# A change to a kernel

A Trainium2 kernel in raw Bass. Each change is traced through the code before it is run; then its result is given, and at the end why.

## The inputs

From the reference program:

~~~python
D_MODEL = 1024
BATCH = 1
SEQ = 256
DEPTH = 2
N_MIXERS = 3
BLOCK = 128
RMS_EPS = 1e-6
SWA_HEADS = 16
SWA_KV_HEADS = 2
SWA_HEAD_DIM = 64
SWA_WINDOW = 128
REL_BUCKETS = 32
REL_MAX_DIST = 128
SB_HEADS = 16
SB_HEAD_DIM = 64
MLA_HEADS = 16
MLA_NOPE_DIM = 64
MLA_ROPE_DIM = 32
MLA_V_DIM = 64
MLA_Q_RANK = 384
MLA_KV_RANK = 256
ROPE_THETA = 10000.0
FFN_DIM = 2816
N_EXPERTS = 8
TOP_K = 2
EXPERT_DIM = 3584
kernel_name = 'hybrid_swa_stickbreak_mla_moe_trunk'
_drawn_inputs = setup_inputs
def setup_inputs(seed: int = 0) -> dict:
    key = jax.random.key(seed)
    ks = jax.random.split(key, 24)
    f32 = jnp.float32
    nA, nB, nC = _n_layers_of(0), _n_layers_of(1), _n_layers_of(2)
    n_dense, n_moe = len(range(0, DEPTH, 2)), len(range(1, DEPTH, 2))
    def w(k, shape, fan_in):
        return jax.random.normal(k, shape, f32) * (fan_in ** -0.5)
    def gain(k, shape):
        return 1.0 + 0.02 * jax.random.normal(k, shape, f32)
    qkv_a = (SWA_HEADS + 2 * SWA_KV_HEADS) * SWA_HEAD_DIM
    mla_down = MLA_Q_RANK + MLA_KV_RANK + MLA_ROPE_DIM
    return {
        'x': jax.random.normal(ks[0], (BATCH, SEQ, D_MODEL), f32),
        'rel_bias': 0.5 * jax.random.normal(ks[1], (REL_BUCKETS, SWA_HEADS), f32),
        'attn_norm': gain(ks[2], (DEPTH, D_MODEL)),
        'ffn_norm': gain(ks[3], (DEPTH, D_MODEL)),
        'final_norm': gain(ks[4], (D_MODEL,)),
        'swa_w_qkv': w(ks[5], (nA, D_MODEL, qkv_a), D_MODEL),
        'swa_b_qkv': 0.02 * jax.random.normal(ks[6], (nA, qkv_a), f32),
        'swa_sinks': 0.5 * jax.random.normal(ks[7], (nA, SWA_HEADS), f32),
        'swa_w_o': w(ks[8], (nA, SWA_HEADS * SWA_HEAD_DIM, D_MODEL), SWA_HEADS * SWA_HEAD_DIM),
        'sb_w_qkv': w(ks[9], (nB, D_MODEL, 3 * SB_HEADS * SB_HEAD_DIM), D_MODEL),
        'sb_w_o': w(ks[10], (nB, SB_HEADS * SB_HEAD_DIM, D_MODEL), SB_HEADS * SB_HEAD_DIM),
        'mla_w_down': w(ks[11], (nC, D_MODEL, mla_down), D_MODEL),
        'mla_q_norm': gain(ks[12], (nC, MLA_Q_RANK)),
        'mla_w_uq': w(ks[13], (nC, MLA_Q_RANK, MLA_HEADS * (MLA_NOPE_DIM + MLA_ROPE_DIM)), MLA_Q_RANK),
        'mla_kv_norm': gain(ks[14], (nC, MLA_KV_RANK)),
        'mla_w_ukv': w(ks[15], (nC, MLA_KV_RANK, MLA_HEADS * (MLA_NOPE_DIM + MLA_V_DIM)), MLA_KV_RANK),
        'mla_w_o': w(ks[16], (nC, MLA_HEADS * MLA_V_DIM, D_MODEL), MLA_HEADS * MLA_V_DIM),
        'ffn_w_gate': w(ks[17], (n_dense, D_MODEL, FFN_DIM), D_MODEL),
        'ffn_w_up': w(ks[18], (n_dense, D_MODEL, FFN_DIM), D_MODEL),
        'ffn_w_down': w(ks[19], (n_dense, FFN_DIM, D_MODEL), FFN_DIM),
        'moe_router': w(ks[20], (n_moe, D_MODEL, N_EXPERTS), D_MODEL),
        'moe_w_gate': w(ks[21], (n_moe, N_EXPERTS, D_MODEL, EXPERT_DIM), D_MODEL),
        'moe_w_up': w(ks[22], (n_moe, N_EXPERTS, D_MODEL, EXPERT_DIM), D_MODEL),
        'moe_w_down': w(ks[23], (n_moe, N_EXPERTS, EXPERT_DIM, D_MODEL), EXPERT_DIM),
    }
def setup_inputs(seed=0):
    import zlib
    import numpy as np
    out = dict(_drawn_inputs(seed))
    spreads = {}
    factors = {'final_norm': 2.872, 'swa_sinks': 5.349}
    for name, (base, spread) in spreads.items():
        noise = np.random.default_rng([zlib.crc32(name.encode()), seed]).standard_normal(out[name].shape)
        drawn = base * np.exp(spread * noise) if base else spread * noise
        out[name] = __import__('jax').numpy.asarray(drawn.astype(out[name].dtype))
    for name, factor in factors.items():
        out[name] = (out[name] * factor).astype(out[name].dtype)
    return out
~~~

## The kernel

This version passes the check below. Parts that the changes do not touch are left out, as marked.

~~~python
from contextlib import ExitStack
import numpy as np
import concourse.bass as bass
from concourse import mybir
F32 = mybir.dt.float32
F32R = mybir.dt.float32r
I32 = mybir.dt.int32
ALU = mybir.AluOpType
ACT = mybir.ActivationFunctionType
AX = mybir.AxisListType
P = 128
SEQ, D = 256, 1024
TB = SEQ // P
DT = D // P
HALF = 512
DH = D // HALF
# ... lines 17 to 20 left out
GROUP = 4
# ... lines 22 to 24 left out
E, EDIM = 8, 3584
BT = HALF // P
QUAD = 32
GROUPS = P // QUAD
CHUNKS = 3
CAP = CHUNKS * QUAD
SPAN = EDIM // GROUPS
PART = SPAN // 2
SPAN_TILES = SPAN // P
OUT = D // GROUPS
# ... lines 35 to 41 stand in the diff
SUMS = 16 * CHUNKS
SUM_STARTS = 16 * (TB + 1)
EPS = 1e-6
SCALE = HD ** -0.5
MASKED = -1e30
SOFT_TOP = 30.0
# ... lines 48 to 50 left out
HALF_T = DT // 2
RAW = 7
SPLIT = 3
FFN_BLOCKS = -(-FFN_TILES // BT)
# ... lines 55 to 64 left out
def unit_ends():
    ends, at = [], {}
    def add(name, *keys):
# ... lines 68 to 96 left out
C_IDENT, C_TRI, C_BEFORE, C_FLIP, C_IOTA = 0, P, 2 * P, 3 * P, 4 * P
# ... lines 98 to 128 left out
class Uses:
    def __init__(self):
        self.at, self.fills, self.frees, self.next = {}, [0] * 8, [0] * 8, 0
    def use(self, key, bank=None, counted=True):
        if bank is None:
            bank = self.next
# ... lines 135 to 139 left out
def plan():
# ... lines 141 to 152 left out
        for half in range(2):
            u.use(("s1", g, half), banks[half])
        for half in range(2):
            u.use(("s0", g, half), banks[2 + half])
    def swa_transposes(g, banks):
        for t, bank in enumerate(banks):
# ... lines 159 to 169 left out
    for tb, bank in enumerate((4, 5)):
        u.use(("wo0", 0, tb), bank)
    u.use(("oT0", 1), 6)
    for tb, bank in enumerate((2, 7)):
# ... lines 174 to 179 left out
        for j, bank in enumerate(banks):
# ... lines 181 to 198 left out
    for j, bank in ((2, 6), (3, 2)):
# ... lines 200 to 206 left out
        for half in range(2):
# ... lines 208 to 224 left out
    for kind in ("g", "u", "hidT"):
        for b in range(2 * CHUNKS):
# ... lines 227 to 231 left out
    u.use(("gather", 0), 1)
    u.use(("gather", 1), 3)
# ... lines 234 to 237 left out
IN_LOOP = {"g", "u", "y", "next", "gather", "hidT"}
def looped(key):
    return (key if isinstance(key, str) else key[0]) in IN_LOOP
class Steps:
    def __init__(self, engine, sem):
        self.engine, self.sem, self.n, self.i, self.each = engine, sem, 0, None, 0
    def mark(self, instruction):
        instruction.then_inc(self.sem, 1)
        self.n += 1
    def settle(self):
# ... lines 248 to 253 stand in the diff
    ctx = ExitStack()
    with ctx:
        def sb(name, shape, dt=F32):
            return ctx.enter_context(nc.sbuf_tensor(name, shape, dt))
        def sem(name):
            return ctx.enter_context(nc.semaphore(name))
        unit_size = HALF_T * HALF
        raw_area = sb("raw_area", [P, RAW * unit_size])
        x = sb("x", [P, TB, D])
        h = sb("h", [P, TB, D])
        qT = sb("qT", [P, FT, SEQ])
        kv_area = sb("kv_area", [P, 4096])
        work = sb("work", [P, 4608])
# ... lines 267 to 270 left out
        first_columns = sb("first_columns", [P, 2 * DT])
        columns = sb("columns", [P, OTHERS])
        first_biases = sb("first_biases", [P, 2])
        gain_row = sb("gain_row", [P, D])
# ... lines 275 to 303 left out
        slot_sum = sb("slot_sum", [P, CHUNKS, 3])
        slot_spare = sb("slot_spare", [P, CHUNKS])
        slot_row = [sb(f"slot_row{c}", [P, 1], I32) for c in range(CHUNKS)]
        slot_token = sb("slot_token", [P, CHUNKS])
# ... lines 308 to 323 left out
        slots = [area[:, n * SLOT:(n + 1) * SLOT] for area in (raw_area, late_area) for n in range(SLOTS // 2)]
# ... lines 325 to 328 left out
        ident = ident_tile[:, :]
        tri = consts[:, C_TRI:C_TRI + P]
        before = consts[:, C_BEFORE:C_BEFORE + P]
        flip = consts[:, C_FLIP:C_FLIP + P]
        iota = consts[:, C_IOTA:C_IOTA + SEQ]
# ... lines 334 to 339 left out
        gains = [c for n in range(2) for c in (first_columns[:, n * DT:(n + 1) * DT],
                                               columns[:, QKV_TILES + n * DT:QKV_TILES + (n + 1) * DT])]
        spread = gain_row[:, 0:SEQ]
        diagonal = gain_row[:, HALF:HALF + SEQ].rearrange("p (t s) -> p t s", t=TB)
        kv_rows = work[:, HALF:2 * HALF].rearrange("p (t n) -> p t n", t=TB)
        bias_rows = work[0:H, 0:2 * WINDOW]
        w0 = 3 * P * GROUP
        score = [area.rearrange("p (a k) -> p a k", a=GROUP) for area in
                 (h[:, :, :].rearrange("p t d -> p (t d)")[:, 0:w0], work[:, 0:w0], work[:, w0:2 * w0])]
        probs = work[:, 2 * w0:3 * w0]
# ... lines 350 to 355 left out
        soft = [pair(work, 4 + n) for n in range(2)]
        stick = ([pair(h[:, :, :].rearrange("p t d -> p (t d)"), n) for n in range(2)] + [pair(work, n) for n in range(4)]
                 + soft)
        fail_high = [pair(hid, 2 * n) for n in range(2)]
        fail_low = [pair(hid, 2 * n + 1) for n in range(2)]
        f_silu = work[:, 0:2 * HALF]
        f_prod = work[:, 2 * HALF:4 * HALF]
        f_gate = work[:, 4 * HALF:6 * HALF]
# ... lines 364 to 370 stand in the diff
        x_gained = [work[:, w0 + n * HALF:w0 + (n + 1) * HALF] for n in range(TB)]
        w0 = (SLOTS // 2) * SLOT
        gathered = late_area[:, w0:w0 + DT * CAP].rearrange("p (t s) -> p t s", t=DT)
        w0 = split_size + input_size
        hidden_turned = late_area[:, w0:w0 + CHUNKS * SPAN].rearrange("p (s c k) -> p s c k", s=SPAN_TILES, c=CHUNKS)
        y_sb = qT[:, 0:CHUNKS, 0:OUT]
        h_rows = kv_area[0:CAP, 0:D]
        quad_logits = kv_area[:, D:D + SEQ]
        place_back = kv_area[:, D:D + CHUNKS * SEQ].rearrange("p (c s) -> p c s", c=CHUNKS)
        slot_rows = consts[:, C_SLOT:C_SLOT + CHUNKS]
        minus_slot_rows = consts[:, C_SLOT + CHUNKS:C_SLOT + 2 * CHUNKS]
        bank = ctx.enter_context(nc.psum_tensor("bank", [P, 8, HALF], F32))
        bias_dram = nc.dram_tensor("bias_dram", [H, 2 * WINDOW], F32)
        h_dram = nc.dram_tensor("h_dram", [SEQ, D], F32)
        sum_dram = nc.dram_tensor("sum_dram", [(SEQ + CAP) * GROUPS, OUT], F32)
        def sum_rows(r0, r1):
            return sum_dram[r0 * GROUPS:r1 * GROUPS, :].rearrange("(r q) n -> r (q n)", q=GROUPS)
        load_full = [sem(f"load_full{n}") for n in range(SLOTS)]
        loads_used = sem("loads_used")
        scattered = sem("scattered")
        x_added = sem("x_added")
        place_back_ready = sem("place_back_ready")
# ... lines 393 to 474 left out
        def freed(ins, key):
            ins.then_inc(psum_free[USES[key][0]], 1)
        def taken(eng, key, i=None):
            b, _, n = USES[key]
            eng.wait_ge(psum_free[b], i * FREES[b] + (n + 1) if looped(key) else n + 1)
# ... lines 480 to 501 left out
        def make_high_halves(act, n):
            r, c = n % RAW, narrow.get(n, HALF)
            act.wait_ge(raw_full[r], 16)
            for part, signal in ((0, half_high), (1, high_done)):
                tiles = slice(part * HALF_T // 2, (part + 1) * HALF_T // 2)
                nc.scalar.copy(high[n % SPLIT][:, tiles, 0:c], raw[r][:, tiles, 0:c]).then_inc(signal, 1)
        def make_low_halves(dve, n, halves):
            r, c = n % RAW, narrow.get(n, HALF)
            for part, made, signal in ((0, half_high, half_low), (1, high_done, low_done)):
                dve.wait_ge(made, halves if part == 0 else n + 1)
                tiles = slice(part * HALF_T // 2, (part + 1) * HALF_T // 2)
                nc.vector.tensor_tensor(low[n % SPLIT][:, tiles, 0:c], raw[r][:, tiles, 0:c],
                                        high[n % SPLIT][:, tiles, 0:c].bitcast(F32), ALU.subtract).then_inc(signal, 1)
# ... lines 515 to 519 left out
        def make_low_half(dve, n, part):
            dve.wait_ge(high_done, n + 1)
            tiles = slice(part * HALF_T // 2, (part + 1) * HALF_T // 2)
            ins = nc.vector.tensor_tensor(low[n % SPLIT][:, tiles, :], raw[n % RAW][:, tiles, :],
                                          high[n % SPLIT][:, tiles, :].bitcast(F32), ALU.subtract)
            if part == 1:
# ... lines 526 to 530 left out
        def by_tiles(slot):
            return slot[:, :, :].rearrange("p t (c n) -> p (t c) n", c=2)
        def by_rows(slot):
            return slot[:, :, :].rearrange("p (t c) n -> p t (c n)", c=DH)
        def probabilities(engine, g):
            s = score[g % 3]
            for tb, c0, c1 in ((1, 0, 2 * P), (0, 2 * P, 3 * P)):
                inv = inverse[:, g % 3, tb, :].unsqueeze(2).to_broadcast([P, GROUP, c1 - c0])
# ... lines 539 to 548 stand in the diff
        @block.sync
        def _(sp):
            for tb in range(TB):
                sp.dma_start(x[:, tb, :], a["x"][0, tb * P:(tb + 1) * P, :]).then_inc(x_loaded[tb], 16)
            def load(n, dst, src):
                if n >= RAW:
                    sp.wait_ge(low_done, n - RAW + 1)
                sp.dma_start(dst, src).then_inc(raw_full[n % RAW], 16)
            def row_half(n, w, k, c0, c1):
                r0 = k * HALF_T * P
                load(n, raw[n % RAW][:, :, 0:c1 - c0],
                     w[r0:r0 + HALF_T * P, c0:c1].rearrange("(t p) n -> p t n", p=P))
            def columns(n, w, c0, c1):
                for k in range(2):
                    row_half(n + k, w, k, c0, c1)
            def deep_half(n, w, lo):
                load(n, by_tiles(raw[n % RAW]), w[:, lo:lo + SEQ].rearrange("(t p) n -> p t n", p=P))
            def deep_columns(n, w, c0):
                for c in range(2):
                    deep_half(n + c, w, c0 + c * SEQ)
            def quarters(n, w, c0):
                for k in range(2):
                    for dh in range(DH):
                        m, r0, lo = n + DH * k + dh, k * HALF_T * P, c0 + dh * HALF
# ... lines 573 to 581 left out
            sp.dma_start(consts[:, P:C_COLS], a["consts"][:, P:C_COLS]).then_inc(consts_loaded, 16)
            deep_half(AT["q0"] + 2, w, HALF)
            sp.wait_ge(rows_stored, 16)
            sp.dma_start(hankel,
                         bass.AP(bias_dram, 1, [[1, P], [2 * WINDOW, H], [1, WINDOW]])).then_inc(hankel_loaded, 16)
# ... lines 587 to 597 left out
            quarters(AT["v1"], a["sb_w_qkv"][0], 2 * D)
            quarters(AT["wo1"], a["sb_w_o"][0], 0)
            def slot_clear(m):
                if m < SLOTS // 2:
                    last = -(-(m + 1) * SLOT // unit_size)
                    sp.wait_ge(low_done, N_MOE - RAW + last)
                else:
                    full(sp, ("wo1", 0 if m == SLOTS // 2 else DH - 1, TB - 1))
            def expert_loads(e, i):
                for m in range(LOADS):
                    if m >= SLOTS:
                        load_used(sp, m - SLOTS, 0 if i is None else i)
                    elif i is None:
# ... lines 611 to 626 stand in the diff
            sp.wait_ge(items_ready, 1)
            items = sp.value_load(n_items[0:1, 0:1], min_val=E, max_val=PASSES * E)
            with sp.If(items > E):
                with sp.Fori(E, items, E) as before_pass:
                    with sp.Fori(0, E) as e:
                        expert_loads(e, before_pass + e)
            sp.wait_ge(summed, (items - 1) * SUMS + SUM_STARTS)
            for tb in range(TB):
                sp.dma_start(x[:, tb, :], sum_rows(tb * P, (tb + 1) * P)).then_inc(x_back, 16)
            for tb in range(TB):
                for dh in range(DH):
                    if dh == 0:
                        sp.wait_ge(h_ready, TB * DH * (len(NORMS) - 1 - LATE) + tb + 1)
                    else:
                        sp.wait_ge(half_scaled, tb + 1)
                    cols = slice(dh * HALF, (dh + 1) * HALF)
                    sp.dma_start(a["out"][0, tb * P:(tb + 1) * P, cols], h[:, tb, cols]).then_inc(stored, 16)
            sp.wait_ge(stored, 16 * TB * DH)
        @block.gpsimd
        def _(pool):
# ... lines 647 to 669 left out
            taken(pool, "columns")
# ... lines 671 to 673 left out
            pool.dma_start(router[:, :, 0:E], a["moe_router"][0].rearrange("(t p) e -> p t e", p=P)).then_inc(router_loaded, 16)
            pool.wait_ge(router_loaded, 16)
            nc.gpsimd.tensor_tensor(router[:, :, 0:E], router[:, :, 0:E],
                                    gains[3].unsqueeze(2).to_broadcast([P, DT, E]), ALU.mult).then_inc(router_ready, 1)
# ... lines 678 to 683 left out
            for tb in range(TB):
                pool.wait_ge(h_ready, (tb + 1) * DH)
                rows = slice(tb * P, (tb + 1) * P)
                pool.dma_start(h_dram[rows, :], h[:, tb, :]).then_inc(h_stored, 16)
                pool.dma_start(sum_rows(tb * P, (tb + 1) * P), x[:, tb, :]).then_inc(summed, 16)
            pool.dma_start(sum_rows(SEQ, SEQ + CAP), x[0:CAP, 0, :]).then_inc(summed, 16)
# ... lines 690 to 700 stand in the diff
                    if c != 1:
                        taken(pool, ("y", c // 2), i)
                    pool.sem_inc(pool_steps, 1)
# ... lines 704 to 709 stand in the diff
        @block.scalar
        def _(act):
            def load_gain(k):
                name, layer = NORMS[k]
                row = a[name].rearrange("(o d) -> o d", o=1) if layer is None else a[name][layer:layer + 1]
                if k > LATE:
                    act.wait_ge(h_ready, TB * DH * (k - LATE))
                act.dma_start(gain_row[:, :], row.to_broadcast([P, D])).then_inc(gain_loaded, 16)
# ... lines 718 to 720 left out
            steps = Steps(act, act_steps)
            def added(name):
                return lambda tb, dh: taken(act, (name, dh, tb))
# ... lines 724 to 855 left out
            for kind, b in block_order(FFN_BLOCKS):
                if kind == "gate" and whole_depth(("ffn", kind, b)):
                    for c in range(2):
# ... lines 859 to 861 left out
                        nc.scalar.activation(f_silu[:, cols], f_gate[:, cols], ACT.Silu).then_inc(silu_done, 1)
                    continue
                split_to(end(("ffn", kind, b)) + (1 if (kind, b) == ("down", FFN_BLOCKS - 1) else SPLIT - 1))
                if kind == "gate":
                    for c in range(2 if b < FFN_BLOCKS - 1 else 1):
                        taken(act, ("fg", b, c))
                        cols = slice(c * HALF, (c + 1) * HALF)
                        nc.scalar.activation(f_silu[:, cols], f_gate[:, cols], ACT.Silu).then_inc(silu_done, 1)
# ... lines 870 to 915 left out
            def routed_part(j):
                b = full(act, ("xT", j))
                freed(nc.scalar.copy(routed[:, 2 * j:2 * j + 2, :].rearrange("p t s -> p (t s)"), b), ("xT", j))
            norm(3, added("wo1"), lambda: routed_part(1))
            routed_part(3)
            nc.scalar.preload_act_table(ACT.Exp)
            load_gain(4)
            act.wait_ge(gap_ready, 1)
            nc.scalar.activation(picks[:, 5, :], picks[:, 4, :], ACT.Exp).then_inc(gap_exp, 1)
            nc.scalar.preload_act_table(ACT.Silu)
# ... lines 926 to 941 stand in the diff
                p = full(act, ("y", 1), i)
                freed(nc.scalar.copy(y_sb[:, 2, :], p[:, 0:OUT]), ("y", 1))
# ... lines 944 to 952 stand in the diff
                act.wait_ge(x_added, n + 1)
                squares(n // DH, n % DH)
            act.wait_ge(total_sq_ready, TB * (k + 1))
            nc.scalar.activation(root[:, :], total_sq[:, :], ACT.Sqrt, scale=1.0 / D, bias=eps[:, :]).then_inc(root_ready, TB)
            act.wait_ge(rstd_ready, 1)
            for tb in range(TB):
                act.wait_ge(half_gained[tb], 1)
                nc.scalar.mul(h[:, tb, HALF:D], x_gained[tb], rstd[:, k, tb:tb + 1]).then_inc(half_scaled, 1)
        @block.vector
        def _(dve):
            V = nc.vector
            steps = Steps(dve, dve_steps)
# ... lines 965 to 969 left out
            def add_to_x(key, tb, dh, i=None, scale=None):
                b = full(dve, key, i)
                part = x[:, tb, dh * HALF:(dh + 1) * HALF]
                if scale is None:
                    ins = V.tensor_tensor(part, part, b, ALU.add)
# ... lines 975 to 981 left out
            def norm(k, name=None, unit=None):
                def inverse_root(tb, sums):
                    dve.wait_ge(sumsq_ready, sums)
                    V.tensor_tensor(total_sq[:, tb:tb + 1], sumsq[:, tb, 0:1], sumsq[:, tb, 1:2],
                                    ALU.add).then_inc(total_sq_ready, 1)
                    dve.wait_ge(root_ready, TB * k + tb + 1)
                    steps.mark(V.reciprocal(rstd[:, k, tb:tb + 1], root[:, tb:tb + 1]))
                def scaled(tb, halves=range(DH)):
                    for dh in halves:
                        cols = slice(dh * HALF, (dh + 1) * HALF)
                        V.scalar_tensor_tensor(h[:, tb, cols], x[:, tb, cols], rstd[:, k, tb:tb + 1], gain_row[:, cols],
                                               ALU.mult, ALU.mult).then_inc(h_ready, 1)
# ... lines 994 to 1017 left out
            def input_part_low(name, j):
                inputs[0] += 1
                dve.wait_ge(input_high_ready, inputs[0])
                part = slice(2 * j, 2 * j + 2)
# ... lines 1022 to 1032 left out
            def row_scales(k, unit=None):
                dve.wait_ge(sumsq_ready, TB * DH * (k + 1))
                V.tensor_tensor(total_sq[:, :], sumsq[:, :, 0], sumsq[:, :, 1], ALU.add).then_inc(total_sq_ready, TB)
# ... lines 1036 to 1040 left out
                V.tensor_tensor(diagonal, ident.unsqueeze(1).to_broadcast([P, TB, P]),
                                rstd[:, k, :].unsqueeze(2).to_broadcast([P, TB, P]), ALU.mult).then_inc(diagonal_ready, 1)
# ... lines 1043 to 1048 left out
            def late_norm(k, name, unit, early, scales=(None, None)):
                def add(dh, tb):
# ... lines 1051 to 1093 left out
            V.tensor_scalar(minus_sinks[:, :].rearrange("p (g f j) -> p g f j", g=H // GROUP, f=2),
                            sinks[:, :].rearrange("p (g j f) -> p g f j", g=H // GROUP, f=2),
                            -1.0, None, ALU.mult).then_inc(minus_sinks_ready, 1)
            spread_scales(0)
            b = full(dve, "columns")
            V.tensor_scalar(first_biases[:, :], b[:, 0:2], SCALE, None, ALU.mult).then_inc(first_biases_ready, 1)
# ... lines 1100 to 1110 left out
            def biased(g):
# ... lines 1112 to 1114 left out
                for kind, c0, c1 in (("s1", 0, 2 * P), ("s0", 2 * P, 3 * P)):
                    for half in range(2):
                        first = GROUP * g + half
# ... lines 1118 to 1145 left out
            V.tensor_tensor(qT[:, 0:2, :], b.rearrange("p (t s) -> p t s", t=2), by_token(spread),
                            ALU.mult).then_inc(first_queries_ready, 1)
# ... lines 1148 to 1188 left out
            for kind, b in block_order(FFN_BLOCKS):
                if whole_depth(("ffn", kind, b)):
                    for c in range(2):
                        cols = slice(c * HALF, (c + 1) * HALF)
                        n = AT[("ffn", kind, b)] + c
                        if kind == "gate":
                            halves_added(("fg", b, c), n, f_gate[:, cols])
                            gate = f_gate[:, cols].rearrange("p (t s) -> p t s", t=2)
                            V.tensor_tensor(gate, gate, by_token(spread), ALU.mult).then_inc(gate_scaled, 1)
                        else:
# ... lines 1199 to 1202 left out
                            V.tensor_tensor(f_prod[:, cols], f_silu[:, cols], f_up[:, cols], ALU.mult).then_inc(prod_ready, 1)
# ... lines 1204 to 1225 left out
                elif kind == "down" and b < FFN_BLOCKS - 2:
                    ffn_low(b + 1)
                    if b == 1:
                        V.tensor_scalar(mask_scale[:, :], ident, -MASKED, None, ALU.mult).then_inc(masks_ready, 1)
# ... lines 1230 to 1233 left out
            for j in range(FT // 2):
                if j >= 2:
                    sums = head_sums[j % 2]
                    halves_added(("q1", j), AT["q1"] + j, sums)
                    V.scalar_tensor_tensor(qT[:, 2 * j:2 * j + 2, :], sums.rearrange("p (t s) -> p t s", t=2), SCALE,
                                           by_token(spread), ALU.mult, ALU.mult).then_inc(heads_ready, 1)
# ... lines 1240 to 1246 left out
            def keys_scaled(j):
                V.tensor_tensor(kT[:, 2 * j:2 * j + 2, :], head_sums[j % 2].rearrange("p (t s) -> p t s", t=2),
                                by_token(spread), ALU.mult).then_inc(heads_ready, 1)
            def clamp(b):
# ... lines 1251 to 1254 left out
                V.tensor_scalar(soft[b % 2], bank[:, lo:lo + 2, 0:3 * P], SOFT_TOP, None, ALU.min).then_inc(clamped_ready, 1)
            def soft_plus(b):
                lo = 2 * (b % 2)
                dve.wait_ge(soft_ready, b + 1)
                V.tensor_tensor(soft[b % 2], bank[:, lo:lo + 2, 0:3 * P], soft[b % 2], ALU.max).then_inc(fail_ready, 1)
# ... lines 1260 to 1300 left out
            def link(ins):
                steps.mark(ins)
                steps.settle()
# ... lines 1304 to 1316 left out
            def largest(values, top, first, spare):
                link(V.tensor_reduce(top, values, axis=AX.X, op=ALU.max))
                link(V.tensor_tensor(spare[0], values, wide(top), ALU.is_equal))
                link(V.tensor_tensor(spare[0], spare[0], dsc, ALU.mult))
                link(V.tensor_reduce(spare[1], spare[0], axis=AX.X, op=ALU.max))
                link(V.tensor_tensor(first, spare[0], wide(spare[1]), ALU.is_equal))
            largest(logits, K[0], R[1], (R[2], K[1]))
            link(V.scalar_tensor_tensor(R[3], R[1], -3e38, logits, ALU.mult, ALU.add))
            largest(R[3], K[2], R[4], (R[5], K[3]))
            V.tensor_tensor(K[4], K[2], K[0], ALU.subtract).then_inc(gap_ready, 1)
            V.tensor_tensor(R[6], R[1], R[4], ALU.add).then_inc(picks_ready, 1)
            last_scaled()
            b = full(dve, "places")
            link(V.scalar_tensor_tensor(R[9], b[:, 0:TB * E].rearrange("p (t e) -> p t e", t=TB), 1.0, R[6],
                                        ALU.add, ALU.mult))
            link(V.tensor_scalar(posm[:, :, :], R[9], -1.0, None, ALU.add))
            def choose(e):
                steps.mark(V.tensor_copy(pcol[:, :, :], posm[:, :, e]))
                steps.settle()
                for tb in range(TB):
                    ins = V.tensor_scalar(place[:, tb, :], iota[:, 0:CAP], pcol[:, tb, :], None, ALU.is_equal)
                ins.then_inc(place_ready, 1)
            def choose_weights(e):
                V.tensor_copy(token[:, :, 1:2], comb[:, :, e]).then_inc(weights_ready, 1)
# ... lines 1341 to 1347 stand in the diff
                        ins = V.tensor_copy(slot_sum[j * QUAD:(j + 1) * QUAD, c, :], next_slots[c * QUAD:(c + 1) * QUAD, :])
                link(ins)
                link(V.tensor_tensor(slot_spare[:, :], slot_sum[:, :, 2], minus_slot_rows, ALU.mult))
                link(V.scalar_tensor_tensor(slot_spare[:, :], slot_sum[:, :, 0], float(GROUPS), slot_spare[:, :],
                                            ALU.mult, ALU.add))
# ... lines 1353 to 1364 stand in the diff
                choose_weights(bass.ds((i + 1) & (E - 1), 1))
                p = full(dve, "next", i)
                steps.mark(V.tensor_copy(next_slots[0:CAP, :], p[0:CAP, 0:3]))
                freed(V.tensor_copy(next_token[0:CAP, :], p[0:CAP, 0:1]), "next")
                for b in range(2 * CHUNKS):
# ... lines 1370 to 1392 stand in the diff
            freed(ins, "places")
            taken(dve, "places")
            for n in range(1, PASSES):
                V.tensor_scalar(crowd[:, n:n + 1], crowd[:, 0:1], float(n * CAP), float(E), ALU.is_gt, ALU.mult)
            link(V.memset(crowd[:, PASSES:PASSES + 1], float(E)))
            link(V.tensor_reduce(crowd[:, PASSES + 1:PASSES + 2], crowd[:, 1:PASSES + 1], axis=AX.X, op=ALU.add))
            V.tensor_copy(n_items[:, :], crowd[:, PASSES + 1:PASSES + 2]).then_inc(items_ready, 1)
            dve.wait_ge(gap_exp, 1)
            link(V.tensor_scalar(K[6], K[5], 1.0, None, ALU.add))
            link(V.reciprocal(K[7], K[6]))
            link(V.tensor_tensor(K[8], K[5], K[7], ALU.mult))
            link(V.tensor_tensor(R[7], R[1], wide(K[7]), ALU.mult))
            link(V.tensor_tensor(R[8], R[4], wide(K[8]), ALU.mult))
            link(V.tensor_tensor(comb[:, :, :], R[7], R[8], ALU.add))
            choose_weights(slice(0, 1))
            gathered_part("first gather")
            b = full(dve, "first slots")
            steps.mark(V.tensor_copy(next_slots[0:CAP, :], b[0:CAP, 0:3]))
            steps.settle()
# ... lines 1412 to 1422 stand in the diff
            V.tensor_tensor(x_gained[1], x[:, 1, HALF:D], gain_row[:, HALF:D], ALU.mult).then_inc(half_gained[1], 1)
            dve.wait_ge(sumsq_ready, len(NORM_ORDER) * (k + 1))
            V.tensor_tensor(total_sq[:, :], sumsq[:, :, 0], sumsq[:, :, 1], ALU.add).then_inc(total_sq_ready, TB)
            dve.wait_ge(root_ready, TB * (k + 1))
            V.reciprocal(rstd[:, k, :], root[:, :]).then_inc(rstd_ready, 1)
            dve.wait_ge(rstd_ready, 1)
            for tb in range(TB):
                V.scalar_tensor_tensor(h[:, tb, 0:HALF], x[:, tb, 0:HALF], rstd[:, k, tb:tb + 1], gain_row[:, 0:HALF],
                                       ALU.mult, ALU.mult).then_inc(h_ready, 1)
        @block.tensor
        def _(pe):
# ... lines 1434 to 1687 left out
            def ffn_down(b):
                n0 = AT[("ffn", "down", b)]
                pe.wait_ge(f_low_ready, b + 1)
                for k in range(end(("ffn", "down", b)) - n0 + 1):
# ... lines 1692 to 1694 left out
                    steps = [(tb, s, dh) for tb in range(TB) for s in range(2) for dh in range(DH)]
                    if b == FFN_BLOCKS - 1:
                        steps = [(tb, s, dh) for dh in range(DH) for tb in range(TB) for s in range(2)]
                    for tb, s, dh in steps:
                        key = ("fy", dh, tb)
                        first = b == 0 and k == 0 and s == 0
                        last = b == FFN_BLOCKS - 1 and s == 1
# ... lines 1702 to 1711 left out
            for kind, b in block_order(FFN_BLOCKS):
                if kind == "down":
                    ffn_down(b)
                else:
                    middle = None
                    if (kind, b) == ("gate", 0):
                        middle = lambda: turned_half("hT1", 1, "wo0")
                    elif (kind, b) == ("up", 0):
                        middle = lambda: scales_spread(1)
# ... lines 1721 to 1744 left out
            for name in ("q1", "k1"):
                for n in range(2):
                    middle = None
                    if (name, n) == ("q1", 0):
                        middle = lambda: turned_half("hT2", 1, "fy")
                    elif (name, n) == ("q1", 1):
                        middle = lambda: scales_spread(2)
# ... lines 1752 to 1843 left out
            mm(b[:, E:3 * E], ones[:, :], chosen, False, False, skip_group_check=True)
            filled(mm(b[:, 2 * E:3 * E], ones[:, :], chosen[:, 0:E], False, True, skip_group_check=True), "places")
            def first_gather():
                for q in range(2):
                    b = begin(pe, ("first gather", q))
# ... lines 1849 to 1853 left out
                    filled(ins, ("first gather", q))
            def transposed_rows(i):
                pe.wait_ge(rows_gathered, i * 16 + 16)
                for q in range(2):
                    b = begin(pe, ("gather", q), i)
                    for n in range(4):
                        t = 4 * q + n
                        ins = nc.tensor.transpose(b[:, n * CAP:(n + 1) * CAP], h_rows[:, t * P:(t + 1) * P], ident[0:CAP, 0:CAP])
                    filled(ins, ("gather", q))
            def slot_sums(key, i=None):
                b = begin(pe, key, i)
                for tb in range(TB):
# ... lines 1866 to 1872 stand in the diff
                    ins.then_inc(loads_used, 1)
            def quad(j):
                return slice(j * QUAD, (j + 1) * QUAD)
            def gate_or_up(kind, m0, i):
                for t in range(DT):
                    w = load(m0 + t, i)
                    for b in range(2 * CHUNKS):
                        key = (kind, b)
                        out = begin(pe, key, i) if t == 0 else bank[:, USES[key][0], :]
                        for j in range(GROUPS):
                            c0 = j * SPAN + b % 2 * PART
                            ins = mm(out[quad(j), 0:PART], gathered[:, t, quad(b // 2)], w[:, c0:c0 + PART],
                                     t == 0, t == DT - 1, skip_group_check=True)
                        if t == DT - 1:
                            filled(ins, key)
                    load_done(ins, m0 + t)
            def transposed_hidden(i):
                for b in range(2 * CHUNKS):
                    if b % 2 == 0:
                        for half in range(2):
                            taken(pe, ("u", b + half), i)
                    out = begin(pe, ("hidT", b), i)
# ... lines 1895 to 1903 stand in the diff
                    for s in range(SPAN_TILES):
                        if s == SPAN_TILES // 2:
                            w[1] = load(m + 1, i)
                        for c in range(CHUNKS):
                            if (j, s) == (0, 0) or (j, s) == (0, 4):
                                taken(pe, ("hidT", 2 * c + s // 4), i)
                            first, final = (j, s) == (0, 0), (j, s) == (GROUPS - 1, SPAN_TILES - 1)
                            key = ("y", c // 2)
                            out = begin(pe, key, i) if first and c != 1 else bank[:, USES[key][0], :]
                            cols = slice(c % 2 * OUT, (c % 2 + 1) * OUT)
                            for q in range(GROUPS):
                                part, c0 = divmod(s * D + q * OUT, SLOT)
                                ins = mm(out[quad(q), cols], hidden_turned[:, s, c, quad(j)], w[part][:, c0:c0 + OUT],
                                         first and c != 1, final, skip_group_check=True)
                            if final and c > 0:
                                filled(ins, key)
# ... lines 1920 to 1928 stand in the diff
                pe.wait_ge(place_ready, i + 2)
                pe.wait_ge(weights_ready, i + 2)
# ... lines 1931 to 1942 stand in the diff
                            ins = mm(bank[:, tb * GROUPS + q, 0:OUT], place_back[quad(q), c, tokens(tb)],
                                     y_sb[quad(q), c, :], c == 0, c == CHUNKS - 1, skip_group_check=True)
                    ins.then_inc(scattered, 1)
            keep_clock(("first gather", 1), 1)
            pe.wait_ge(place_ready, 1)
            first_gather()
            pe.wait_ge(weights_ready, 1)
# ... lines 1950 to 1958 stand in the diff
def kernel(**inputs):
    import concourse.bacc as bacc
    from concourse.bass_utils import run_bass_kernel_spmd
    nc = bacc.Bacc("TRN2", target_bir_lowering=False, num_devices=1)
    arrays = {name: np.ascontiguousarray(inputs[name]) for name in INPUTS}
    arrays["consts"] = constants()
    arrays["onehot"] = bucket_rows()
    a = {name: nc.dram_tensor(f"in_{name}", v.shape, F32, kind="ExternalInput").ap() for name, v in arrays.items()}
    a["out"] = nc.dram_tensor("result", (1, SEQ, D), F32, kind="ExternalOutput").ap()
    build(nc, a)
    result = run_bass_kernel_spmd(nc, [{f"in_{name}": v for name, v in arrays.items()}], core_ids=[0])
    return result.results[0]["result"]
~~~

## The check

Each version is built for the chip and then run in the instruction-level simulator with its race detector on. The run must end, and the outputs must be finite and agree with the reference within bounds. A version can fail by a data race, a semaphore race, a deadlock, NaN or inf, wrong values, a read of memory that it has not written, or a refusal by the build. The simulator fills memory that was never written with NaN and refuses most reads of bytes that still belong to an earlier tile.

## Change 1, to the kernel above

~~~diff
--- before.py
+++ after.py
@@ -35,7 +35,7 @@
 SLOTS = 8
 SLOT = EDIM
 LOADS = 2 * DT + 2 * GROUPS
-ROUNDS = LOADS // SLOTS
+LANDED = (16, 32, 64)
 PASSES = -(-SEQ // CAP)
 QKV_TILES = (H + 2 * KV) * HD // P
 OTHERS = QKV_TILES + 2 * DT
@@ -248,6 +248,8 @@
         self.engine.wait_ge(self.sem, self.n if self.i is None else self.i * self.each + self.n)
     def loop(self, i, each):
         self.i, self.each, self.start = i, each, self.n
+    def after(self, count):
+        self.i = count
     def end(self):
         assert self.n - self.start == self.each, (self.n - self.start, self.each)
 def build(nc, a):
@@ -364,7 +366,7 @@
         f_up = work[:, 6 * HALF:8 * HALF]
         head_sums = [work[:, n * HALF:(n + 1) * HALF] for n in range(2)]
         routed = qT
-        act_up = work[:, 0:CHUNKS * SPAN].rearrange("p (c s q) -> p c s q", c=CHUNKS, s=SPAN_TILES)
+        act_up = work[:, 0:CHUNKS * SPAN].rearrange("p (c f) -> p c f", c=CHUNKS)
         w0 = CHUNKS * SPAN
         place = work[:, w0:w0 + TB * CAP].rearrange("p (t s) -> p t s", t=TB)
         w0 += TB * CAP
@@ -539,10 +541,7 @@
                 ins = engine.tensor_tensor(s[:, :, c0:c1], s[:, :, c0:c1], inv, ALU.mult)
             ins.then_inc(probs_ready[g], 1)
         def swiglu_part(b):
-            c, part = b // 2, b % 2
-            return act_up[:, c, :, part * P // 2:(part + 1) * P // 2].rearrange("p s q -> p q s")
-        def by_steps(p):
-            return p[:, 0:PART].rearrange("p (q s) -> p q s", s=SPAN_TILES)
+            return act_up[:, b // 2, b % 2 * PART:(b % 2 + 1) * PART]
         def turned_tiles(b):
             return slice(0, 4) if b % 2 == 0 else slice(4, SPAN_TILES)
         block = ctx.enter_context(nc.Block())
@@ -611,16 +610,25 @@
                         slot_clear(m)
                     else:
                         load_used(sp, m - SLOTS + LOADS, i - 1)
+                    slot, arrived = slots[m % SLOTS], load_full[m % SLOTS]
                     if m < 2 * DT:
                         kind, t = ("gate", "up")[m // DT], m % DT
                         src = a["moe_w_" + kind][0][bass.ds(e, 1), t * P:(t + 1) * P, :].rearrange("o d f -> (o d) f")
-                    else:
-                        j, part = (m - 2 * DT) // 2, m % 2
-                        src = a["moe_w_down"][0][bass.ds(e, 1), j * SPAN:(j + 1) * SPAN, :].rearrange(
-                            "o (p s) d -> (o p) (s d)", s=SPAN_TILES)[:, part * SLOT:(part + 1) * SLOT]
-                    sp.dma_start(slots[m % SLOTS], src).then_inc(load_full[m % SLOTS], 16)
-            for n in range(SLOTS):
-                sp.sem_inc(load_full[n], 16 * ROUNDS)
+                        sp.dma_start(slot, src).then_inc(arrived, 16)
+                        continue
+                    j, part = (m - 2 * DT) // 2, m % 2
+                    r0 = j * SPAN
+                    w = a["moe_w_down"][0][bass.ds(e, 1), r0:r0 + SPAN, :].rearrange("o f d -> (o f) d")
+                    middle = SPAN_TILES // 2 * P
+                    half = w[middle:middle + P, part * HALF:(part + 1) * HALF]
+                    tiles = w[0:middle, :] if part == 0 else w[middle + P:SPAN, :]
+                    if part == 1:
+                        sp.dma_start(slot[:, 0:HALF], half).then_inc(arrived, 16)
+                    c0 = part * HALF
+                    sp.dma_start(slot[:, c0:c0 + middle * D // P].rearrange("p (t n) -> p t n", n=D),
+                                 tiles.rearrange("(t p) n -> p t n", p=P)).then_inc(arrived, 16)
+                    if part == 0:
+                        sp.dma_start(slot[:, SLOT - HALF:SLOT], half).then_inc(arrived, 16)
             expert_loads(0, None)
             with sp.Fori(1, E) as i:
                 expert_loads(i, i)
@@ -690,11 +698,13 @@
             pool.wait_ge(h_stored, 16 * TB)
             pool.wait_ge(items_ready, 1)
             items = pool.value_load(n_items[0:1, 0:1], min_val=E, max_val=PASSES * E)
-            with pool.Fori(0, items - 1) as i:
+            def rows_for_next(i):
                 taken(pool, "next", i)
                 pool.sem_inc(pool_steps, 1)
                 pool.indirect_dma_start(out=h_rows, out_offset=None, in_=h_dram[:, :],
                                         in_offset=bass.IndirectOffsetOnAxis(next_token[0:CAP, 0:1], 0)).then_inc(rows_gathered, 16)
+            with pool.Fori(0, items - 1) as i:
+                rows_for_next(i)
                 pool.wait_ge(slots_ready, i * CHUNKS + CHUNKS)
                 pool.wait_ge(summed, i * SUMS + SUM_STARTS)
                 for c in range(CHUNKS):
@@ -704,6 +714,7 @@
                     pool.indirect_dma_start(out=sum_dram[:, :],
                                             out_offset=bass.IndirectOffsetOnAxis(slot_row[c][:, 0:1], 0),
                                             in_=y_sb[:, c, :], in_offset=None, compute_op=ALU.add).then_inc(summed, 16)
+            rows_for_next(items - 1)
             pool.wait_ge(gain_loaded, 16 * (len(NORMS) - LATE))
             pool.wait_ge(x_added, DH)
             nc.gpsimd.tensor_tensor(x_gained[0], x[:, 0, HALF:D], gain_row[:, HALF:D], ALU.mult).then_inc(half_gained[0], 1)
@@ -926,16 +937,15 @@
             def gathered_part(name, i=None):
                 b = full(act, (name, 0), i)
                 freed(nc.scalar.copy(gathered[:, 0:4, :], b[:, 0:4 * CAP].rearrange("p (t s) -> p t s", t=4)), (name, 0))
-            def item(i, last):
+            def item(i):
                 for b in range(2 * CHUNKS):
                     p = full(act, ("g", b), i)
-                    freed(nc.scalar.activation(swiglu_part(b), by_steps(p), ACT.Silu), ("g", b))
+                    freed(nc.scalar.activation(swiglu_part(b), p[:, 0:PART], ACT.Silu), ("g", b))
                 for b in range(0, 2 * CHUNKS, 2):
                     p = full(act, ("hidT", b), i)
                     freed(nc.scalar.copy(hidden_turned[:, turned_tiles(b), b // 2, :],
                                          p.rearrange("p (s k) -> p s k", s=4)), ("hidT", b))
-                if not last:
-                    gathered_part("gather", i)
+                gathered_part("gather", i)
                 act.wait_ge(summed, i * SUMS + SUM_STARTS)
                 p = full(act, ("y", 0), i)
                 freed(nc.scalar.copy(y_sb[:, 0:2, :], p.rearrange("p (c n) -> p c n", c=2)), ("y", 0))
@@ -944,9 +954,8 @@
             gathered_part("first gather")
             act.wait_ge(items_ready, 1)
             items = act.value_load(n_items[0:1, 0:1], min_val=E, max_val=PASSES * E)
-            with act.Fori(0, items - 1) as i:
-                item(i, False)
-            item(items - 1, True)
+            with act.Fori(0, items) as i:
+                item(i)
             k = len(NORMS) - 1
             nc.scalar.preload_act_table(ACT.Sqrt)
             for n in range(TB * DH):
@@ -1341,7 +1350,7 @@
             def gathered_part(name, i=None):
                 b = full(dve, (name, 1), i)
                 freed(V.tensor_copy(gathered[:, 4:8, :], b[:, 0:4 * CAP].rearrange("p (t s) -> p t s", t=4)), (name, 1))
-            def item(i, last):
+            def item(i):
                 dve.wait_ge(summed, i * SUMS + SUM_STARTS)
                 for j in range(GROUPS):
                     for c in range(CHUNKS):
@@ -1353,12 +1362,6 @@
                 link(V.tensor_tensor(slot_spare[:, :], slot_spare[:, :], slot_rows, ALU.add))
                 for c in range(CHUNKS):
                     V.tensor_copy(slot_row[c][:, :], slot_spare[:, c:c + 1]).then_inc(slots_ready, 1)
-                if last:
-                    link(V.tensor_scalar(slot_token[:, :], slot_sum[:, :, 2], -float(SEQ), float(SEQ), ALU.mult, ALU.add))
-                    link(V.tensor_tensor(slot_token[:, :], slot_token[:, :], slot_sum[:, :, 0], ALU.add))
-                    for c in range(CHUNKS):
-                        ins = V.tensor_scalar(place_back[:, c, :], iota, slot_token[:, c:c + 1], None, ALU.is_equal)
-                    ins.then_inc(place_back_ready, 1)
                 here = posm[:, :, bass.ds(i & (E - 1), 1)]
                 steps.mark(V.tensor_scalar(here, here, -float(CAP), None, ALU.add))
                 choose(bass.ds((i + 1) & (E - 1), 1))
@@ -1370,23 +1373,26 @@
                     p = full(dve, ("u", b), i)
                     taken(dve, ("g", b), i)
                     weight = slot_sum[:, b // 2, 1:2]
-                    freed(V.scalar_tensor_tensor(swiglu_part(b), by_steps(p), weight, swiglu_part(b), ALU.mult, ALU.mult),
+                    freed(V.scalar_tensor_tensor(swiglu_part(b), p[:, 0:PART], weight, swiglu_part(b), ALU.mult, ALU.mult),
                           ("u", b))
                 for b in range(1, 2 * CHUNKS, 2):
                     p = full(dve, ("hidT", b), i)
                     freed(V.tensor_copy(hidden_turned[:, turned_tiles(b), b // 2, :],
                                         p[:, 0:3 * P].rearrange("p (s k) -> p s k", s=3)), ("hidT", b))
-                if not last:
-                    gathered_part("gather", i)
-                    return
+                gathered_part("gather", i)
+            def last_rows_added():
+                link(V.tensor_scalar(slot_token[:, :], slot_sum[:, :, 2], -float(SEQ), float(SEQ), ALU.mult, ALU.add))
+                link(V.tensor_tensor(slot_token[:, :], slot_token[:, :], slot_sum[:, :, 0], ALU.add))
+                for c in range(CHUNKS):
+                    ins = V.tensor_scalar(place_back[:, c, :], iota, slot_token[:, c:c + 1], None, ALU.is_equal)
+                ins.then_inc(place_back_ready, 1)
                 dve.wait_ge(x_back, 16 * TB)
                 for tb in range(TB):
                     dve.wait_ge(scattered, tb + 1)
                     for dh in range(DH):
                         first = tb * GROUPS + 2 * dh
                         part = x[:, tb, dh * HALF:(dh + 1) * HALF].rearrange("p (q n) -> p q n", q=2)
-                        V.tensor_tensor(part, part, bank[:, first:first + 2, 0:OUT],
-                                        ALU.add).then_inc(x_added, 1)
+                        V.tensor_tensor(part, part, bank[:, first:first + 2, 0:OUT], ALU.add).then_inc(x_added, 1)
             V.tensor_copy(token[:, :, :].rearrange("p t c -> p (t c)"), consts[:, C_TOKEN:C_TOKEN + 3 * TB])
             choose(slice(0, 1))
             ins = V.tensor_reduce(crowd[:, 0:1], b[:, TB * E:(TB + 1) * E], axis=AX.X, op=ALU.max)
@@ -1412,11 +1418,12 @@
             freed(V.tensor_copy(next_token[0:CAP, :], b[0:CAP, 0:1]), "first slots")
             dve.wait_ge(items_ready, 1)
             items = dve.value_load(n_items[0:1, 0:1], min_val=E, max_val=PASSES * E)
-            with dve.Fori(0, items - 1) as i:
+            with dve.Fori(0, items) as i:
                 steps.loop(i, 7)
-                item(i, False)
+                item(i)
                 steps.end()
-            item(items - 1, True)
+            steps.after(items)
+            last_rows_added()
             k = len(NORMS) - 1
             dve.wait_ge(gain_loaded, 16 * (k - LATE + 1))
             dve.wait_ge(x_added, TB * DH)
@@ -1866,7 +1873,7 @@
                     ins = mm(b[0:CAP, 0:3], place[:, tb, :], token[:, tb, :], tb == 0, tb == TB - 1)
                 filled(ins, key)
             def load(m, i):
-                pe.wait_ge(load_full[m % SLOTS], i * (16 * ROUNDS) + 16 * (ROUNDS + m // SLOTS + 1))
+                pe.wait_ge(load_full[m % SLOTS], i * LANDED[-1] + LANDED[m // SLOTS])
                 return slots[m % SLOTS]
             def load_done(ins, m):
                 if m not in LOAD_ENDS:
@@ -1895,9 +1902,9 @@
                     tiles = turned_tiles(b)
                     for s in range(tiles.start, tiles.stop):
                         c0 = (s - tiles.start) * P
-                        ins = nc.tensor.transpose(out[:, c0:c0 + P], act_up[:, b // 2, s, :], ident)
+                        ins = nc.tensor.transpose(out[:, c0:c0 + P], act_up[:, b // 2, s * P:(s + 1) * P], ident)
                     filled(ins, ("hidT", b))
-            def expert_down(i, last):
+            def expert_down(i):
                 for j in range(GROUPS):
                     m = 2 * DT + 2 * j
                     w = [load(m, i), None]
@@ -1920,9 +1927,9 @@
                         if s == SPAN_TILES // 2:
                             load_done(ins, m)
                     load_done(ins, m + 1)
-                    if j == 1 and not last:
+                    if j == 1:
                         transposed_rows(i)
-            def item(i, last):
+            def item(i):
                 for q in (1, 3):
                     begin(pe, ("g", q), i)
                 gate_or_up("g", 0, i)
@@ -1931,12 +1938,13 @@
                 slot_sums("next", i)
                 gate_or_up("u", DT, i)
                 transposed_hidden(i)
-                expert_down(i, last)
-                if not last:
-                    return
+                expert_down(i)
+            def last_scattered(i):
                 pe.wait_ge(place_back_ready, 1)
                 for n in range(2):
                     taken(pe, ("y", n), i)
+                for q in (1, 3):
+                    taken(pe, ("gather", q // 2), i)
                 for tb in range(TB):
                     for c in range(CHUNKS):
                         for q in range(GROUPS):
@@ -1950,9 +1958,11 @@
             slot_sums("first slots")
             pe.wait_ge(items_ready, 1)
             items = pe.value_load(n_items[0:1, 0:1], min_val=E, max_val=PASSES * E)
-            with pe.Fori(0, items - 1) as i:
-                item(i, False)
-            item(items - 1, True)
+            for e in range(E - 1):
+                item(e)
+            with pe.Fori(E - 1, items) as i:
+                item(i)
+            last_scattered(items - 1)
 INPUTS = ["x", "rel_bias", "attn_norm", "ffn_norm", "final_norm", "swa_w_qkv", "swa_b_qkv", "swa_sinks", "swa_w_o",
           "sb_w_qkv", "sb_w_o", "ffn_w_gate", "ffn_w_up", "ffn_w_down", "moe_router", "moe_w_gate", "moe_w_up",
           "moe_w_down"]
~~~

### Trace

1. The diff, in order.
   - `LANDED = (16, 32, 64)` replaces `ROUNDS`: thresholds on `load_full`.
   - `Steps.after(count)` sets `self.i`.
   - `act_up`, `swiglu_part`: flat layout in `work`; `by_steps` goes.
   - `expert_loads`: each down load becomes two DMAs; the preset `sem_inc` goes.
   - Pool: `rows_for_next`, also called once after the loop (`h_rows`, `rows_gathered`).
   - Scalar: `Fori(0, items)`, with `gathered_part` in every item.
   - Vector: the last-item code moves to `last_rows_added`, after `Fori(0, items)` and `steps.after(items)`.
   - Tensor: new `load` thresholds, contiguous transposes, gather in every item, items 0 to 6 unrolled, `last_scattered` with waits for banks 1 and 3.

2. `LANDED`. `LOADS` = 16 + 8 = 24 and `SLOTS` = 8, so a slot gets one gate load (m 0..7), one up load (8..15) and one down load (16..23). The increments are 16, 16 and 2 × 16, cumulatively 16, 32, 64. PE waits for `i * LANDED[-1] + LANDED[m // SLOTS]`: item 0 needs 16, 32, 64; item 1 needs 80, 96, 128; item 7 needs 464, 480, 512. Could one of the two down DMAs satisfy 64 alone? No: 64 is the total of everything issued to that point, so both must be complete. The Trainium skill's DMA page warns that an intermediate count does not tell which bytes landed; here only full totals are awaited. The removed `sem_inc` of 48 is matched by the removed 48 in the threshold.

3. Down layout. `SPAN` = 896, `SPAN_TILES` = 7, `middle` = 384. Part 0 puts tiles 0..2 at columns 0..3071 and the first half of tile 3 at 3072..3583. Part 1 puts the second half at 0..511 and tiles 4..6 at 512..3583. The reader uses `divmod(s * D + q * OUT, SLOT)`: s=3, q=0 gives (0, 3072); s=3, q=2 gives (1, 0); s=4 gives (1, 512); s=6, q=3 gives (1, 3328), ending at 3584. Every address agrees and all of each slot is written. A weight row at tile s, partition p is f = 128s + p.

4. Does the hidden layout follow? Gate columns `c0 = j * SPAN + b % 2 * PART` go to `act_up[:, c, b%2*448 : ...]`, so `act_up` holds f directly. The transpose of columns `s * P:(s + 1) * P` puts f = 128s + p on partition p. That matches step 3. Tile 3 spans columns 384..511, across both parts, but `taken(pe, ("u", b + half), i)` waits for both. The size remains 3 × 896 = 2688 columns.

5. The gather after the last item. PE now waits for `rows_gathered` at `i * 16 + 16` with i = items−1; that is items increments. Pool gives items−1 in its loop and one in `rows_for_next(items - 1)`. The added gather writes `kv_area[0:96, 0:1024]`; `place_back` starts at column 1024, so they are disjoint. Its index comes from `next_token`, written in every Vector item before ("next") is freed. An earlier reader of `h_rows` is the previous item's transposes on PE, ahead of `slot_sums("next", i)`, whose release Pool awaits. The PSUM page states that matmuls complete in program order, which closes this WAR.

6. The PE trip count. Items 0..6 are unrolled, then `Fori(E - 1, items)` runs from 7. With items = 8 that is one trip; with 16, nine. Scalar and Vector run 0..items−1. Is the sequence equal on all? Yes, each has `items` trips, with i numbering the same items.

7. PSUM in `last_scattered`. It writes banks `tb * GROUPS + q`, 0 to 7. The last gather now occupies 1 and 3 (`u.use(("gather", 0), 1)`, `u.use(("gather", 1), 3)`). The added loop takes `("gather", 0)` and `("gather", 1)` at i = items−1, released by the Scalar and Vector copies in that item. The y results are taken too, and the hidden copies were awaited in `expert_down`. No bank conflict shows.

8. The wait before that is `place_back_ready`, raised by Vector in `last_rows_added`. Does `slot_sum` still belong to item items−1 there? It is written only at the head of an item, so yes. The first two instructions there are `link(...)`, that is `steps.mark(ins)` and `steps.settle()`; the count needs checking.

9. The marks per Vector item: the `slot_sum` copies' link is 1, the three `slot_spare` links make 4, `here` is 5, the copy to `pcol` in `choose` is 6, `next_slots` is 7. That equals `steps.loop(i, 7)`, and `end` asserts it. Call S the value of `self.n` when `loop` is called; it is stored as `self.start`, and `n` is never lowered. In trip i after k marks the semaphore holds S + 7i + k, and `settle` waits for `self.i * self.each + self.n` = 7i + S + k. Trip 0 with k=1: S+1 against S+1. Trip 3 with k=4: S+25 against S+25. Trip 7 with k=4: S+53 against S+53. The loop is consistent.

10. After the loop, with items = 8, `dve_steps` holds S + 56. The traced `self.n` is S + 7, since the body was traced once. `after` does only `self.i = count`, so `self.i` = 8. Does anything subtract the traced 7? `end` contains only the assertion and `after` touches only `i`. The first `link` in `last_rows_added` marks once: the semaphore reaches S + 57 and `self.n` is S + 8. `settle` waits for 8 × 7 + S + 8 = S + 64. The shortfall is 7. For items = 16: the semaphore is S + 113, the wait S + 120, again 7 short.

11. Could the passing code's convention excuse this? There the loop ran items−1 trips, leaving S + 7(items−1), and the first trailing link needed S + 7(items−1) + 1. With `n` = S + 8, the multiplier that fits is items−2, the last trip's index. By the same rule the fitting multiplier now is items−1, while `items` is passed. The old code therefore gives no support for `items`.

12. Could another increment supply the missing 7? `dve_steps` is the semaphore of `Steps(dve, dve_steps)`, and printed increments come only from `mark` on Vector. Later marks sit behind the blocked wait on the same queue. Lines that are left out show no other source.

13. Consequences: Vector stops before `place_back`, so `place_back_ready` stays 0; PE stops in `last_scattered`, `scattered` stays 0, `x_added` stays 0, Scalar and Pool stop on it, and SP stops waiting for scaled halves.

14. Weighing: the loads, layouts, gather and banks agree. The one fault is the wait that is 7 too high, met on every schedule and for every `items`. Nothing earlier among the printed lines fails. The forecast is a hang after the expert loop.

Verdict before the run: it deadlocks (chance of passing: 4 in 100).

### Result

The version deadlocked.

~~~text
DeadlockException: Deadlock detected!
simulate(): machine quiescent with 15 timeline(s) still parked — deadlock:
  Core 0: DVE waits for an instruction of its own.
  The program has branches, so an instruction said to be still to come may never run.
  Core 0: DVE is stuck at I-2274 (TensorTensor, kernel.py:1385): dve_steps (Sem203) is 102 and must be >= 109. DVE I-2274 (TensorTensor, kernel.py:1385) would add 1, but DVE is stuck at it.
  Core 0: ACT is stuck at I-1372 (Activation, kernel.py:742): x_added (Sem110) is 0 and must be >= 1. DVE I-2283 (TensorTensor, kernel.py:1395) would add 1, but comes 6 instructions after I-2274, where DVE is stuck; 3 more instructions would add to it.
  Core 0: PL is stuck at I-810 (TensorTensor, kernel.py:720): x_added (Sem110) is 0 and must be >= 2. DVE I-2283 (TensorTensor, kernel.py:1395) would a
~~~

## Trying a fix

Step 10 found it. The message's wait, 109 against 102 on `dve_steps`, gives S = 45 and `items` = 8: 45 + 57 against 45 + 64. A repair must count the traced body once; `after` is the place, since it defines the count after a loop.

~~~diff
--- before.py
+++ after.py
@@ -250,5 +250,5 @@
         self.i, self.each, self.start = i, each, self.n
     def after(self, count):
-        self.i = count
+        self.i, self.n = count, self.start
     def end(self):
         assert self.n - self.start == self.each, (self.n - self.start, self.each)
~~~

With `self.n` back at S, the first trailing `link` waits for 56 + 46 = 102 and the second for 103, exactly what its marks supply; any `items` fits. `end` has asserted before the reset, and no later printed line needs the old `n`. Vector can then raise `place_back_ready`. What the hang hid remains a risk: `last_scattered` over all eight banks, and the extra gather, whose waits match by count. Chance of passing: 85 in 100.

The patched version passed the check.

The run confirms that the count after the loop is right and that the check passes with the loads, the layouts, the extra gather and `last_scattered` in place; the patched version was not run on a chip. It ran these inputs alone, so `items` = 16 rests on the arithmetic. The hang had not hidden the extra gather, as the try says: the message has Scalar at its first wait on `x_added`, behind the last item's `gathered_part`, which needs that gather; only what comes after it and the comparison of values stayed unseen. The patch cures the fault: the two waits in `last_rows_added` ask for 7 less, but each still asks for every mark made before it; no wait is dropped, and no order is added. It gives up no overlap and no part of the change.

## Why change 1 failed

After a loop whose body was traced once, trips times marks per trip may be added only to a count that leaves the traced body out. If the count already includes the traced body, the multiplier is the number of trips less one, which is the last trip's index where the loop counts from 0 in steps of 1. The rule comes from `settle` and `loop`. Before the change no `after` call existed, and the trailing item kept the loop's own index. On a chip the wait could not be met either; the Trainium skill's page on hangs lists unsatisfiable waits as a cause (not run).

The trace in hindsight. The forecast before the run was right, by the real cause. Step 10 decided it, and step 11 found the multiplier that fits an unreset `self.n`, items − 1. The patched version keeps `items` and resets `self.n` to `self.start`, which gives the same sum. Step 12 rested in part on left-out lines when it excluded another source of increments; the message bears it out, since it names only the stuck instruction as one that would add. The ACT and PL stalls of step 13 are confirmed for `x_added`; the visible text shows nothing of PE and SP. The loads, layouts, gather and PSUM banks judged sound in steps 2 to 7 are unchanged in the patched version, which passed.

To carry over. When a counter traced once inside a runtime loop is used after that loop, recount the first wait behind it: if the traced count already includes one trip, the multiplier is the number of trips less one, wherever the loop's index starts.
